# A change to a kernel

A Trainium2 kernel in raw Bass. Each change is traced through the code before it is run; then its result is given, and at the end why.

## The inputs

From the reference program:

~~~python
D_MODEL = 1024
BATCH = 1
SEQ = 512
DEPTH = 1
CHUNK = 64
D_MIX = D_MODEL
HEAD_DIM = 64
N_HEADS_A = 8
N_HEADS_B = 8
D_A = N_HEADS_A * HEAD_DIM
D_B = N_HEADS_B * HEAD_DIM
SG_BLOCK = 128
Q_BLOCK = 128
D_FF = 2816
CONV_W = 3
EPS = 1e-6
D_IN = 2 * D_A + 3 * D_B + N_HEADS_B
D_MIX_2 = D_MODEL
DN_WIDTH = D_MIX_2 // 2
DN_HEAD_K = 128
DN_HEAD_V = 128
DN_HEADS = DN_WIDTH // DN_HEAD_V
CONV_WIDTH = 4
DF_WIDTH = D_MIX_2 - DN_WIDTH
DF_HEAD_QK = 64
DF_HEAD_V = 2 * DF_HEAD_QK
DF_HEADS = DF_WIDTH // DF_HEAD_V
DN_QK = DN_HEADS * DN_HEAD_K
DN_V = DN_HEADS * DN_HEAD_V
DF_QK = DF_HEADS * 2 * DF_HEAD_QK
DF_V = DF_HEADS * DF_HEAD_V
COL_SIZES = (DN_QK, DN_QK, DN_V, DN_V, DN_HEADS, DN_HEADS, DF_QK, DF_QK, DF_V, DF_V)
IN_COLS = sum(COL_SIZES)
COL_OFFSETS = tuple(int(o) for o in np.cumsum(COL_SIZES)[:-1])
_drawn_inputs = setup_inputs
def setup_inputs(seed=0):
    out = dict(first_inputs(seed))
    for name, value in second_inputs(seed + 1).items():
        if name != "x":
            out[name + "_2"] = value
    return out
def setup_inputs(seed=0):
    import zlib
    import numpy as np
    out = dict(_drawn_inputs(seed))
    spreads = {}
    factors = {'norm_mix_g': 2.924,
     'sg_ln_g': 7.09,
     'norm_ffn_g': 4.031,
     'b_conv': 3.631,
     'dn_out_gain_2': 2.917,
     'q_gain_2': 7.882,
     'k_gain_2': 7.853,
     'lambda_q1_2': 6.177,
     'lambda_k1_2': 8.0,
     'df_out_gain_2': 3.71}
    for name, (base, spread) in spreads.items():
        noise = np.random.default_rng([zlib.crc32(name.encode()), seed]).standard_normal(out[name].shape)
        drawn = base * np.exp(spread * noise) if base else spread * noise
        out[name] = __import__('jax').numpy.asarray(drawn.astype(out[name].dtype))
    for name, factor in factors.items():
        out[name] = (out[name] * factor).astype(out[name].dtype)
    return out
~~~

## The kernel

This version passes the check below. Parts that the changes do not touch are left out, as marked.

~~~python
from contextlib import ExitStack
import numpy as np
import concourse.bass as bass
from concourse import mybir
F32 = mybir.dt.float32
F32R = mybir.dt.float32r
ALU = mybir.AluOpType
ACT = mybir.ActivationFunctionType
AX_X = mybir.AxisListType.X
P = 128
T = 512
D = 1024
KC = D // P
NB = T // P
HD = 64
CH = 64
# ... lines 17 to 19 left out
NEG = -1e30
LEVELS = 6
# ... lines 22 to 51 left out
    return _at - n
C_GMIX, C_GFFN, C_GFIN, C_GN2 = (_cols(KC) for _ in range(4))
C_SGG = _cols(4)
C_FCW = _cols(2 * NFF * 3)
C_FCB = _cols(2 * NFF)
C_DCW = _cols(12 * 4)
# ... lines 58 to 65 stand in the diff
    steps += [("W", b), ("W", b + 1)]
    return _spread([[x] for x in steps], fills)
def _quarters(what, units):
    return [(what, (n, part)) for n in units for part in range(4)]
def _merge(a, b):
# ... lines 71 to 73 left out
def _attention(heads, score="A", weigh="D", turn="B", attend="C", ahead=None):
    slots = []
    for n in range(NB * heads + 3):
        slot = []
        if 1 <= n <= NB * heads:
            slot.append((weigh, n - 1))
        if n < NB * heads:
            slot.append((score, n))
        if ahead and n % NB == 2 and n // NB + 1 < heads:
            slot.append((ahead, n // NB + 1))
        values = [(attend, (n - 6) // NB)] if n >= 6 and (n - 6) % NB == 0 else []
        turned = [(turn, n - 2)] if 2 <= n < NB * heads + 2 else []
# ... lines 86 to 91 left out
def _mix1():
    slots = _attention(8, weigh="N", ahead="K")
    def part(a, b, fills):
# ... lines 95 to 98 left out
    return (products(0, 2) + [("K", 0)] + products(2, 3)[:2] + part(0, 8, products(2, 6)[2:])
            + part(8, 16, _merge(products(6, 9), [("ln", (n, b)) for n in range(3) for b in range(NB)]))
            + part(16, 24, products(9, 11)) + part(24, 27, products(11, 12) + [("gelu", 0)])
            + part(27, 30, [("gate", p) for p in range(4)])
            + part(30, 33, [("split", k) for k in range(7)] + partial[:2])
            + part(33, 35, partial[2:5]) + [("split", 7), ("wo", (0, (7, 8)))] + partial[5:6]
            + [("wo", (1, (7, 8)))] + partial[6:7] + [("wo", (2, (7, 8)))] + partial[7:] + [("wo", (3, (7, 8)))])
def step(b, l):
    return (b // 2) * 2 * LEVELS + 2 * l + b % 2
# ... lines 108 to 176 left out
def build(nc, x_t, wstream, params, consts, sgw_t, sgb, out_t):
    with ExitStack() as ctx:
        here = [16512]
        def place(name, shape, dt, at=None):
            size = 4 * int(np.prod(shape[1:]))
            if at is None:
                at = here[0]
                here[0] += (size + 31) // 32 * 32
            return nc.alloc_sbuf_tensor_at(name, shape, dt, offset=at)
# ... lines 186 to 195 left out
        CON = place("CON", [P, NCON], F32)
        PAR = place("PAR", [P, NPAR], F32)
        RB = place("RB", [P, T], F32)
        SM = place("SM", [P, 320], F32)
        IDR = place("IDR", [P, 8], F32R)
        arena = here[0]
        KB = 1024
        MT = place("MT", [P, 8, T], F32, arena)
        KT1 = place("KT1", [P, 4, T], F32, arena + 16 * KB)
        VB = place("VB", [P, NB, 512], F32, arena + 24 * KB)
        P1 = place("P1", [P, 2, PALL], F32, arena + 32 * KB)
        PT1 = place("PT1", [P, NB, T], F32, arena + 42 * KB)
        NCB = place("NCB", [P, 2, T], F32, arena + 50 * KB)
        NCD = place("NCD", [P, 2, T], F32, arena + 54 * KB)
        FR = place("FR", [P, 3, T], F32, arena + 58 * KB)
        FRP = place("FRP", [P, 2, T], F32R, arena + 58 * KB)
        SGW = place("SGW", [P, 8, P], F32, arena + 64 * KB)
        SGB = place("SGB", [P, 4, P], F32, arena + 68 * KB)
        VA = place("VA", [P, NB, 512], F32, arena + 70 * KB)
        SQV = place("SQV", [P, NB, 512], F32, arena + 78 * KB)
        MH = place("MH", [P, KC, T], F32R, arena + 64 * KB)
        ML = place("ML", [P, KC, T], F32R, arena + 80 * KB)
        AH = place("AH", [P, NFF, T], F32R, arena)
        AL = place("AL", [P, NFF, T], F32R, arena + 44 * KB)
        AB = place("AB", [P, 2, T + 2], F32, arena + 88 * KB)
        YC = place("YC", [P, 2, T], F32, arena + 88 * KB + 4128)
        SQ = place("SQ", [P, 2, T], F32, arena + 96 * KB + 96)
        ACC = SQ[:, 1, :]
        assert arena + 100 * KB + 96 <= 229368, arena
        SQB, ACCB = YC[:, 0, :], YC[:, 1, :]
        KT = place("KT", [P, 4, T], F32, arena)
# ... lines 227 to 240 stand in the diff
        R1 = place("R1", [P, T], F32, TR + 5 * KB)
        R2 = place("R2", [P, T], F32, TR + 7 * KB)
        BR = place("BR", [P, T], F32, TR + 11 * KB)
        SQ2 = place("SQ2", [P, 2, T], F32, TR + 13 * KB)
        ZT = place("ZT", [P, 8, T], F32, TR)
        SQO = place("SQO", [P, 2, T], F32, TR + 16 * KB)
        DQ = place("DQ", [P, 4, T], F32, arena + 72 * KB)
        DK = place("DK", [P, 4, T], F32, arena + 80 * KB)
        DV = place("DV", [P, NB, 512], F32, arena + 88 * KB)
        RS = place("RS", [P, T], F32, arena + 96 * KB)
        ST = place("ST", [P, 4, P], F32, arena + 98 * KB)
# ... lines 252 to 258 left out
        XR = place("XR", [P, KC, T], F32, TR)
        PS = [ctx.enter_context(nc.psum_tensor(f"bank{b}", [P, 512], F32)) for b in range(8)]
# ... lines 261 to 269 left out
        COLS = SM[:, 128:192].rearrange("p (b q h) -> p b q h", b=NB, q=4)
        MXA = SM[:, 192:200]
        R1C, SS2C = SM[:, 272:276], SM[:, 276:280]
        GG = SM[:, 280:288]
        L2C = SM[:, 200:232].rearrange("p (t b) -> p t b", b=NB)
# ... lines 275 to 287 stand in the diff
        w_landed = [sem(f"w_landed{s}") for s in range(RING)]
        hi_landed = [sem(f"hi_landed{s}") for s in range(RING)]
        unit_split, unit_done = sem("unit_split"), sem("unit_done")
        stored, x_spilled = sem("stored"), sem("x_spilled")
        sq_made, sq_added, ss_made = sem("sq_made"), sem("sq_added"), sem("ss_made")
# ... lines 293 to 325 left out
        d_made, d_exp, eg_made, kd_made, vbt_made, nt_made, qe_made = (
            sem(n) for n in ("d_made", "d_exp", "eg_made", "kd_made", "vbt_made", "nt_made", "qe_made"))
        y_mm, ym_made, z_mm, xi_made, xt_mm, xt_made = (
            sem(n) for n in ("y_mm", "ym_made", "z_mm", "xi_made", "xt_mm", "xt_made"))
        u_mm, w_mm, uw_made = sem("u_mm"), sem("w_mm"), sem("uw_made")
# ... lines 331 to 344 left out
        def out_tile(t):
            return (DQ, QT)[t // 4][:, t % 4, :]
# ... lines 347 to 380 left out
        def _(pe):
            def three(out, w, x, k, first, last, flip=False):
                (wh, wl), (xh, xl) = w, x
                for n, (a, b) in enumerate(((wh, xh), (wh, xl), (wl, xh))):
                    if flip:
                        a, b = b, a
                    mm = pe.matmul(out, a, b, start=(first and n == 0), stop=(last and n == 2))
                return mm
            def ring(u, blk, n=P):
                s = u % RING
                return HI[:, s, n * blk:n * (blk + 1)], LO[:, s, n * blk:n * (blk + 1)]
            def product(u, g, made, m0, high=GH, low=GL, ks=range(KC), out=None):
                pe.wait_ge(unit_split, u + 1)
                if g >= 2 and out is None:
                    pe.wait_ge(gemm_freed, g - 1)
                if out is None:
# ... lines 397 to 439 left out
            def spread_rms(n, bank=PS[7]):
                pe.wait_ge(rcol_made, n + 1)
                over_rows(bank, lambda b: RCOL[:, b:b + 1].to_broadcast([P, P])).then_inc(rb_mm, 1)
# ... lines 443 to 480 left out
            def turn(n):
# ... lines 482 to 485 left out
                for j in range(i + 1):
                    mm = pe.transpose(PS[4 + n % 2][:, P * j:P * (j + 1)],
                                      P1[:, h % 2, PCOL[i] + P * j:PCOL[i] + P * (j + 1)], IDENT)
# ... lines 489 to 510 left out
            for what, n in MIX1_ORDER:
# ... lines 512 to 516 left out
                elif what == "A":
                    scores(n)
                elif what == "B":
# ... lines 520 to 565 left out
            def rows_to_columns():
                pe.wait_ge(ba_a, 7)
                for b in range(NB):
                    mm = pe.transpose(PS[4][:, P * b:P * (b + 1)], RS[:, P * b:P * (b + 1)], IDENT)
# ... lines 570 to 580 left out
            def spread_norm(t):
# ... lines 582 to 584 left out
                else:
                    pe.wait_ge(gcb_made, 4)
                over_rows(PS[2 + t % 2], lambda b: L2C[:, t, b:b + 1].to_broadcast([P, P])).then_inc(l2_bc, 1)
            def qk_sums(n):
                pe.wait_ge(qn_sq, n + 1)
# ... lines 590 to 595 stand in the diff
                A, B = banks_for(b)
                if b < 2:
                    pe.wait_ge(l2_made, 8)
                    pe.wait_ge(cols_made, 1)
# ... lines 600 to 609 stand in the diff
                pe.wait_ge(cv_s, 12)
                pe.wait_ge(nt_made, b + 1)
                for h in range(4):
                    mm = pe.transpose(A[:, blk(h)], KT[:, h, blk(b)], IDENT)
                mm.then_inc(tk_mm, 1)
                for h in range(4):
                    mm = pe.transpose(B[:, blk(h)], VT[:, h, blk(b)], IDENT)
                mm.then_inc(tv_mm, 1)
            def inverse_y(b, l):
                A = banks_for(b)[0]
                s = b % 2
                if l == 0:
# ... lines 622 to 658 stand in the diff
                pe.wait_ge(uw_made, 2 * (b + 1))
                if i == 0:
                    pe.wait_ge(dpt_freed, 16)
                    pe.wait_ge(dpv_freed, 4)
                for h in range(4):
                    mm = pe.matmul(PS[6][r:r + 64, blk(h)], KT[:, h, P * b + r:P * b + r + 64], ST[:, h, :],
                                   start=True, stop=True)
                mm.then_inc(ws_mm, 1)
            def scan_output(i):
                b, r = i // 2, 64 * (i % 2)
                pe.wait_ge(vn_made, i + 1)
                pe.wait_ge(qe_made, b + 1)
                if i % 2 == 0 and i:
                    pe.wait_ge(od_made, b)
                elif i == 0:
# ... lines 674 to 682 stand in the diff
                                   start=True, stop=True)
                mm.then_inc(kv_mm, 1)
            def df_scores(n):
                h, i = n // NB, n % NB
                pe.wait_ge(qn_made, 8)
                for c in range(2):
                    if n:
                        pe.wait_ge(dexp, 2 * n + c - 1)
                    pe.matmul(PS[c][:, 0:P * (i + 1)], DQ[64 * c:64 * c + 64, h, blk(i)],
                              DK[64 * c:64 * c + 64, h, 0:P * (i + 1)], start=True, stop=True)\
                      .then_inc(ds_mm, 1)
            def df_turn(n):
# ... lines 695 to 699 left out
                for j in range(n % NB + 1):
                    mm = pe.transpose(PS[6][:, blk(j)], P0[:, n % 3, blk(j)], IDENT)
                mm.then_inc(dpt_mm, 1)
            def df_attend(h):
# ... lines 704 to 706 left out
                for j in range(NB):
                    mm = pe.matmul(PS[7][:, P * j:T], DV[:, j, blk(h)], PT2[:, j, P * j:T],
# ... lines 709 to 717 left out
            def spread_out(t):
# ... lines 719 to 721 left out
                over_rows(PS[3 + t % 2], lambda b: OC[:, t, b:b + 1].to_broadcast([P, P])).then_inc(o_bc, 1)
            for what, n in MIX2_ORDER:
# ... lines 724 to 734 left out
                elif what == "kqv":
                    if n:
                        product(U_KQV + n, G_KQV + n, gl_made, 2 * KC)
                    else:
                        spread_rms(2)
                        pe.wait_ge(r1_made, 1)
                        over_rows(PS[6], lambda b: R1C[:, b:b + 1].to_broadcast([P, P])).then_inc(r1_mm, 1)
# ... lines 742 to 756 left out
                elif what == "dfqk":
                    n, part = n
                    if n < 8:
# ... lines 760 to 763 left out
                        product(U_DFQK + n, G_DFQK + n, gl_made, 2 * KC, ks=range(2 * part, 2 * part + 2))
                    if n >= 1 and part == 1:
# ... lines 766 to 782 left out
                elif what == "A":
                    df_scores(n)
                elif what == "B":
# ... lines 786 to 788 left out
                elif what == "z":
                    n, part = n
                    if n == 0:
                        pe.wait_ge(dexp, 32)
                    product(U_Z + n, G_Z + n, gl_made, 2 * KC, ks=range(2 * part, 2 * part + 2))
# ... lines 794 to 802 left out
        def _(act):
            act.dma_start(PAR[:, :], params).then_inc(par_landed, 16)
            act.dma_start(CON[:, 0:K_CAUSAL], consts[:, 0:K_CAUSAL]).then_inc(con_landed, 16)
# ... lines 806 to 815 left out
            def keep_rms(n, bank=PS[7]):
                act.wait_ge(rb_mm, n + 1)
                act.activation(RB[:, :], bank[:, :], ACT.Copy).then_inc(rb_ready, 1)
# ... lines 819 to 825 left out
            act.dma_start(CON[:, K_CAUSAL:NCON], consts[:, K_CAUSAL:NCON]).then_inc(masks_landed, 16)
            act.dma_start(SGW[:, :, :], sgw_t).then_inc(sg_landed, 16)
            for e in range(2):
                act.dma_start(SGB[64 * e:64 * e + 64, :, :],
                              sgb[:, e, :].unsqueeze(0).to_broadcast([64, 4, P])).then_inc(sg_landed, 16)
# ... lines 831 to 833 left out
            for b in range(NB):
                act.activation(VB[:, b, :], PS[2 + b][:, :], ACT.Copy, scale=RCOL[:, b:b + 1]).then_inc(vb_freed, 1)
            act.wait_ge(unit_done, U_VA + 4)
            for b, bank in enumerate((0, 1, 6, 7)):
                act.activation(VA[:, b, :], PS[bank][:, :], ACT.Gelu, scale=RCOL[:, b:b + 1]).then_inc(va_freed, 1)
# ... lines 839 to 846 left out
            act.activation(IDR[:, :], IDENT[:, 0:8], ACT.Copy).then_inc(idr_made, 1)
            act.wait_ge(negc_ready, 1)
            act.activation(FRP[0:8, 0, :], FR[0:8, 2, :], ACT.Copy).then_inc(negc_high, 1)
            for what, h in MIX1_ORDER:
# ... lines 851 to 857 left out
                elif what == "K":
# ... lines 859 to 861 left out
                    act.activation(NCB[:, h % 2, :], PS[7][:, :], ACT.Copy).then_inc(ncb_made, 1)
# ... lines 863 to 871 left out
                elif what == "B":
# ... lines 873 to 876 left out
                    act.activation(PT1[:, 0:i + 1, P * i:P * (i + 1)],
                                   PS[4 + n % 2][:, 0:P * (i + 1)].rearrange("p (j c) -> p j c", c=P),
                                   ACT.Copy).then_inc(pt_freed, 1)
# ... lines 880 to 883 left out
                elif what == "split":
# ... lines 885 to 888 left out
                    act.activation(MH[:, h, :], MT[:, h, :], ACT.Copy).then_inc(mh_made, 1)
# ... lines 890 to 895 left out
            def feed_forward(i, tt):
# ... lines 897 to 905 left out
                act.activation(AH[:, bass.ds(t, 1), :], YC[:, 0:1, :], ACT.Copy).then_inc(ah_made, 1)
# ... lines 907 to 927 left out
            act.activation(RB[:, :], PS[7][:, :], ACT.Copy).then_inc(rb_ready, 1)
            def rows(stage):
# ... lines 930 to 937 left out
                else:
# ... lines 939 to 943 left out
                    act.activation(RSP[0:4, 0, :], RS[0:4, :], ACT.Copy).then_inc(g_high, 1)
            def tile_of(t):
                return (KT, QT, VT)[t // 4][:, t % 4, :]
            for what, n in MIX2_ORDER:
# ... lines 948 to 952 left out
                elif what == "kqv":
                    act.wait_ge(gemm_freed, G_KQV + n + 1)
                    act.activation(tile_of(n), CB[:, n % 2, 3:T + 3], ACT.Copy,
# ... lines 956 to 963 left out
                elif what in ("cols", "cols3"):
                    for h in range(3) if what == "cols" else (3,):
                        act.wait_ge(gcb_mm, h + 1)
                        act.activation(EG[:, h, :], PS[(2, 3, 7, 2)[h]][:, :], ACT.Copy).then_inc(gcb_made, 1)
# ... lines 968 to 971 left out
                elif what == "dfv" and n == KC - 1:
                    act.wait_ge(rcol_made, 3)
                    act.wait_ge(unit_done, U_DFV + 4)
                    for b, bank in enumerate((0, 1, 6, 7)):
                        act.activation(DV[:, b, :], PS[bank][:, :], ACT.Copy, scale=RCOL[:, b:b + 1])\
# ... lines 977 to 983 left out
                elif what == "dfqk":
                    m, part = n[0] - 1, n[1]
                    if m < 0:
                        continue
                    if part == 0:
# ... lines 989 to 995 left out
                    elif part == 2:
# ... lines 997 to 1002 left out
                elif what == "decay":
                    act.wait_ge(d_made, n + 1)
                    act.activation(AQK[:, n, :, :], AQK[:, n, :, :], ACT.Exp).then_inc(d_exp, 1)
                    if n == NB - 1:
                        act.activation(EG[:, :, :], EG[:, :, :], ACT.Exp).then_inc(eg_made, 1)
# ... lines 1008 to 1014 stand in the diff
                    act.activation(VT[:, :, P * n:P * (n + 1)], heads(PS[2 + 2 * (n % 2)][:, :]), ACT.Copy)\
                       .then_inc(uw_made, 1)
                    act.wait_ge(w_mm, n + 1)
                    act.activation(KT[:, :, P * n:P * (n + 1)], heads(PS[3 + 2 * (n % 2)][:, :]), ACT.Copy)\
                       .then_inc(uw_made, 1)
                elif what == "sb" and n % 2 == 1:
                    act.wait_ge(ot_mm, n + 1)
                    act.activation(QT[:, :, CH * (n - 1):CH * (n + 1)], heads(PS[2][:, :]), ACT.Copy)\
                       .then_inc(od_made, 1)
                elif what == "A":
                    h, i = n // NB, n % NB
# ... lines 1026 to 1035 left out
                elif what == "B":
# ... lines 1037 to 1040 left out
                    act.activation(PT2[:, 0:i + 1, P * i:P * (i + 1)],
                                   PS[6][:, 0:P * (i + 1)].rearrange("p (j c) -> p j c", c=P),
                                   ACT.Copy).then_inc(dpt_freed, 1)
                elif what == "C":
                    act.wait_ge(dpv_mm, n + 1)
                    act.activation(DQ[:, n, :], PS[7][:, :], ACT.Copy).then_inc(dpv_freed, 1)
# ... lines 1047 to 1059 left out
                elif what == "or":
                    tiles = slice(4 * n, 4 * n + 4)
# ... lines 1062 to 1065 left out
                elif what == "oh":
                    act.wait_ge(o_made, n + 1)
                    if n < 4:
                        act.wait_ge(dpv_mm, 4)
                        act.wait_ge(dw_made, 16)
                        act.activation(FH[:, n, :], out_tile(n), ACT.Copy).then_inc(fh_made, 1)
# ... lines 1072 to 1076 left out
        def _(dve):
            chain = [0]
            def then(ins):
                chain[0] += 1
                ins.then_inc(v_chain, 1)
                dve.wait_ge(v_chain, chain[0])
# ... lines 1083 to 1086 left out
            def low(src, k, n, gain=None):
                dve.wait_ge(gh_made, KC * n + k + 1)
                if gain is None:
                    dve.tensor_tensor(GL[:, k, :], src, GH[:, k, :].bitcast(F32), ALU.subtract).then_inc(gl_made, 1)
                else:
                    dve.scalar_tensor_tensor(GL[:, k, :], src, gain, GH[:, k, :].bitcast(F32),
                                             ALU.mult, ALU.subtract).then_inc(gl_made, 1)
# ... lines 1094 to 1110 left out
            def ring_low(u):
                dve.wait_ge(hi_landed[u % RING], 16 * (u // RING + 1))
                dve.wait_ge(w_landed[u % RING], 16 * (u // RING + 1))
                dve.tensor_tensor(LO[:, u % RING, :], RAW[:, u % RING, :], HI[:, u % RING, :].bitcast(F32),
                                  ALU.subtract).then_inc(unit_split, 1)
# ... lines 1116 to 1129 left out
            def over_group(col):
                return col.unsqueeze(2).to_broadcast([P, 8, HD])
            def layer_norm(stage, b):
                groups = VA[:, b, :].rearrange("p (h d) -> p h d", d=HD)
                mean, deviation = LNS[:, 8 * b:8 * b + 8], LNV[:, 8 * b:8 * b + 8]
                if stage == 0:
                    dve.wait_ge(va_freed, b + 1)
                    then(dve.tensor_reduce(mean, groups, AX_X, ALU.add))
                    then(dve.tensor_scalar(mean, mean, 1.0 / HD, None, ALU.mult))
                    dve.tensor_tensor(groups, groups, over_group(mean), ALU.subtract).then_inc(ln_centered, 1)
# ... lines 1140 to 1143 left out
                else:
                    dve.wait_ge(ln_root, 1)
                    then(dve.reciprocal(deviation, deviation))
# ... lines 1147 to 1179 left out
            for what, n in MIX1_ORDER:
# ... lines 1181 to 1192 left out
                elif what == "K":
                    dve.wait_ge(ncb_made, n + 1)
                    then(dve.tensor_tensor(heads(NCD[:, n % 2, :]), heads(NCB[:, n % 2, :]),
                                           CAUSAL[:, 384:512].unsqueeze(1).to_broadcast([P, 4, P]), ALU.add))
                elif what == "A":
# ... lines 1198 to 1205 left out
                elif what == "gate":
                    dve.wait_ge(gate_mm, n + 1)
                    dve.wait_ge(gelu_made, n + 1)
                    then(dve.scalar_tensor_tensor(heads(SQV[:, n, :]), heads(PS[n % 2][:, :]), par(C_SGG + n),
                                                  SGB[:, n, :].unsqueeze(1).to_broadcast([P, 4, P]),
                                                  ALU.mult, ALU.add))
                    dve.tensor_tensor(MT[:, n, :], MT[:, n, :], SQV[:, n, :], ALU.mult).then_inc(gated, 1)
                elif what == "split":
                    dve.wait_ge(mh_made, n + 1)
                    dve.tensor_tensor(ML[:, n, :], MT[:, n, :], MH[:, n, :].bitcast(F32), ALU.subtract)\
# ... lines 1216 to 1225 left out
            then(dve.memset(AB[:, :, 0:2], 0.0))
            c0 = chain[0]
            with dve.Fori(0, NFF // 2) as i:
                for tt in range(2):
                    t = 2 * i + tt
                    for gv in range(2):
# ... lines 1232 to 1235 left out
                        dve.tensor_tensor(LO[:, slot, :], RAW[:, slot, :], HI[:, slot, :].bitcast(F32),
                                          ALU.subtract).then_inc(unit_split, 1)
# ... lines 1238 to 1254 left out
                    dve.tensor_tensor(AL[:, bass.ds(t, 1), :], YC[:, 0:1, :], AH[:, bass.ds(t, 1), :].bitcast(F32),
                                      ALU.subtract).then_inc(al_made, 1)
# ... lines 1257 to 1282 left out
            then(dve.tensor_tensor(SS2C, PS[7][:, NB:2 * NB], R1C, ALU.mult))
            dve.tensor_tensor(SS2C, SS2C, R1C, ALU.mult).then_inc(ms_made, 1)
            dve.wait_ge(rms_made, 3)
            then(dve.reciprocal(RCOL, RCOL))
            dve.tensor_tensor(RCOL, RCOL, R1C, ALU.mult).then_inc(rcol_made, 1)
            dve.wait_ge(rb_ready, 3)
            def rows(stage):
# ... lines 1290 to 1292 left out
                else:
                    dve.wait_ge(ba_a, 4)
                    dve.wait_ge(ba_v, 2)
                    then(dve.tensor_scalar(R1[0:4, :], R1[0:4, :], 0.0, None, ALU.max))
                    then(dve.tensor_tensor(R1[0:4, :], R1[0:4, :], R2[0:4, :], ALU.add))
                    then(dve.tensor_scalar(R1[0:4, :], R1[0:4, :], EA[0:4, :], -1.0, ALU.mult, ALU.mult))
                    for c in range(T // CH):
                        last = dve.tensor_tensor_scan(RS[0:4, CH * c:CH * (c + 1)], ONES[0:4, 0:CH],
                                                      R1[0:4, CH * c:CH * (c + 1)], 0.0, ALU.mult, ALU.add)
                    last.then_inc(ba_v, 1)
                    dve.wait_ge(ba_v, 3)
                    rows_by_chunk = RS[0:4, :].rearrange("p (c n) -> p c n", n=CH)
                    dve.tensor_tensor(R1[0:4, :].rearrange("p (c n) -> p c n", n=CH),
                                      rows_by_chunk[:, :, CH - 1:CH].to_broadcast([4, T // CH, CH]),
                                      rows_by_chunk, ALU.subtract).then_inc(ba_v, 1)
            def tile_of(t):
                return (KT, QT, VT)[t // 4][:, t % 4, :]
            def over_head(col):
                return col.unsqueeze(2).to_broadcast([P, 4, P])
# ... lines 1312 to 1324 stand in the diff
                dve.tensor_tensor(AQK[:, b, :, :], B, AQK[:, b, :, :], ALU.mult).then_inc(nt_made, 1)
            def block_inputs(b):
                s = b % 2
                A, B = (heads(PS[n + 2 * s][:, :]) for n in (2, 3))
                cols = slice(P * b, P * (b + 1))
                dve.wait_ge(tk_mm, b + 1)
                dve.tensor_tensor(KBE[:, s, :, :], A, over_head(COLS[:, b, 2, :]), ALU.mult)
                dve.tensor_tensor(KDEC[:, b, :, :], A, over_head(COLS[:, b, 3, :]), ALU.mult).then_inc(kd_made, 1)
                dve.wait_ge(tv_mm, b + 1)
                dve.tensor_tensor(VBT[:, s, :, :], B, over_head(COLS[:, b, 1, :]), ALU.mult).then_inc(vbt_made, 1)
                dve.wait_ge(eg_made, 1)
                dve.tensor_tensor(QT[:, :, cols], QT[:, :, cols], EG[:, :, cols], ALU.mult).then_inc(qe_made, 1)
            def masked_y(b, l):
# ... lines 1338 to 1354 stand in the diff
                dve.wait_ge(qn_rc, 2 * m + 2)
                dve.scalar_tensor_tensor(tile, tile, par(C_QG if m % 2 == 0 else C_KG), QNR[:, :],
                                         ALU.mult, ALU.mult).then_inc(qn_made, 1)
            def masked_max(n, c):
                h, i = n // NB, n % NB
# ... lines 1360 to 1363 left out
            def difference(n):
# ... lines 1365 to 1368 left out
                then(dve.reciprocal(rc, SU[:, h % 2, 2 * i:2 * i + 2]))
                p = P0[:, n % 3, 0:w]
                dve.tensor_scalar(p, p, rc[:, 0:1], None, ALU.mult)
                then(dve.tensor_scalar(S1[:, 0:1], rc[:, 1:2], NEGLAM, None, ALU.mult))
                dve.scalar_tensor_tensor(p, PB[:, 0:w], S1[:, 0:1], p, ALU.mult, ALU.add).then_inc(dw_made, 1)
            for what, n in MIX2_ORDER:
                if what == "ring":
                    ring_low(n)
                elif what == "lam":
                    dve.wait_ge(g_high, 1)
                    dve.tensor_tensor(RSP[0:4, 1, :], RS[0:4, :], RSP[0:4, 0, :].bitcast(F32), ALU.subtract)\
                       .then_inc(g_split, 1)
                    dve.wait_ge(lam_exp, 1)
                    dve.scalar_tensor_tensor(NEGLAM, LE[:, 1:2], -LAMBDA_INIT, LE[:, 0:1],
                                             ALU.add, ALU.subtract).then_inc(lam_made, 1)
# ... lines 1384 to 1386 left out
                elif what == "ba":
# ... lines 1388 to 1390 left out
                    then(dve.memset(CB[:, :, 0:3], 0.0))
                elif what == "rows":
                    rows(n)
                elif what == "kqv":
                    evacuate(G_KQV + n, U_KQV + n, CB[:, n % 2, 3:T + 3])
                    dve.wait_ge(cv_a, n + 1)
                    for j in (2, 1, 0):
                        tap = dve.scalar_tensor_tensor(tile_of(n), CB[:, n % 2, j:T + j], par(C_DCW + 4 * n + j),
                                                       tile_of(n), ALU.mult, ALU.add)
                        if j:
                            then(tap)
# ... lines 1402 to 1407 left out
                elif what == "cols":
                    dve.wait_ge(cols_mm, 1)
                    dve.memset(ST[:, :, :], 0.0).then_inc(st_made, 1)
                    then(dve.tensor_copy(COLS, PS[4][:, :].rearrange("p (b q r) -> p b q r", b=NB, q=4)[:, :, :, 0:4]))
                    then(dve.tensor_scalar(COLS[:, :, 1, :], COLS[:, :, 1, :], 1.0, None, ALU.add))
                    then(dve.reciprocal(COLS[:, :, 1, :], COLS[:, :, 1, :]))
                    dve.tensor_tensor(COLS[:, :, 2, :], COLS[:, :, 2, :], COLS[:, :, 1, :], ALU.mult)\
# ... lines 1415 to 1421 left out
                elif what == "dfqk":
                    n, part = n
                    if n >= 1 and part >= 2:
                        half = slice(256 * (part - 2), 256 * (part - 1))
                        dve.wait_ge(qn_rt, n)
                        dve.reciprocal(QNR[:, half], QNR[:, half]).then_inc(qn_rc, 1)
                    if n >= 1 and part == 3:
                        normalise_qk(n - 1)
                    if n < 8 and part == 3:
# ... lines 1431 to 1441 left out
                elif what == "sa":
# ... lines 1443 to 1445 left out
                    new = VT[r:r + 64, :, P * b:P * (b + 1)]
                    dve.tensor_tensor(new, new, heads(PS[6][r:r + 64, :]), ALU.subtract).then_inc(vn_made, 1)
                elif what == "sb":
# ... lines 1449 to 1451 left out
                    for h in range(4):
                        last = dve.scalar_tensor_tensor(ST[:, h, :], ST[:, h, :],
                                                        EG[:, h, CH * (n + 1) - 1:CH * (n + 1)],
                                                        PS[7][:, P * h:P * (h + 1)], ALU.mult, ALU.add)
                    last.then_inc(st_made, 1)
                elif what == "A":
# ... lines 1458 to 1466 left out
                elif what == "or":
                    tiles = slice(4 * n, 4 * n + 4)
                    dve.wait_ge(o_rt, n + 1)
                    dve.reciprocal(OC[:, tiles, :], OC[:, tiles, :]).then_inc(o_rc, 1)
                elif what == "og":
# ... lines 1472 to 1474 left out
                    then(dve.scalar_tensor_tensor(o, o, par(C_DFG if n < 4 else C_DNG), ZT[:, n, :],
# ... lines 1476 to 1478 left out
                elif what == "ol":
                    dve.wait_ge(o_made, n + 1)
                    if n < 4:
                        dve.wait_ge(fh_made, n + 1)
                        dve.tensor_tensor(FL[:, n, :], out_tile(n), FH[:, n, :].bitcast(F32), ALU.subtract)\
                           .then_inc(fl_made, 1)
                    else:
                        dve.wait_ge(gh_made, 3 * KC + n - 3)
                        dve.tensor_tensor(GL[:, n, :], out_tile(n), GH[:, n, :].bitcast(F32), ALU.subtract)\
# ... lines 1488 to 1493 left out
                    ring_low(U_WO2 + RING + m)
def _constants():
    con = np.zeros((P, NCON), np.float32)
    i = np.arange(P)
    con[:, K_ID:K_ID + P] = i[:, None] == i[None, :]
# ... lines 1499 to 1509 stand in the diff
    return w.reshape(k // P, P, n // P, P).transpose(2, 1, 0, 3).reshape(n // P, P, 1024)
def _moving(w):
    return w.reshape(4, 2, P, 512).transpose(0, 2, 1, 3).reshape(4, P, 1024)
def _padded(parts):
    out = np.zeros((D, P), np.float32)
    for at, w in parts:
        out[:, at:at + w.shape[1]] = w
    return _tiles(out)
def _stream(i):
# ... lines 1519 to 1522 left out
    qk = np.stack([_tiles(q), _tiles(k)], 1).reshape(8, P, 1024)
    tiles = {"qk": qk, "u": _tiles(u)}
    fqk = np.stack([_tiles(fq), _tiles(fk)], 1).reshape(8, P, 1024)
    up = i["w_up"][0]
    up = np.stack([_tiles(up[:, :FF]), _tiles(up[:, FF:])], 1).reshape(2 * NFF, P, 1024)
    down = i["w_down"][0].reshape(NFF, P, KC, P).transpose(2, 0, 1, 3)
    down = down.reshape(NFF, 8, P, P).transpose(0, 2, 1, 3).reshape(NFF, P, 1024)
    units = [_moving(vb), _moving(va), _padded([(0, w_in[:, 2560:2568])]),
             np.stack([tiles[what][n] for what, n in MIX1_UNITS]), _tiles(i["w_out"][0]),
             up, down, _padded([(0, w_in2[:, 2052:2056]), (32, w_in2[:, 2048:2052])]),
             _tiles(dk), _tiles(dq), _tiles(dv), _moving(fv), fqk, _tiles(fz), _tiles(dz),
             _tiles(np.roll(i["w_out_2"][0], -512, 0))]
    s = np.concatenate(units)
    assert s.shape[0] == UNITS
    return np.ascontiguousarray(s.reshape(UNITS // 2, 2, P, 1024).transpose(0, 2, 1, 3).reshape(UNITS // 2, P, 2048))
def _parameters(i):
    p = np.zeros((P, NPAR), np.float32)
# ... lines 1540 to 1562 left out
def kernel(**inputs):
    import concourse.bacc as bacc
    from concourse.bass_utils import run_bass_kernel_spmd
    i = {name: np.asarray(v) for name, v in inputs.items()}
    arrays = {
        "x_t": np.ascontiguousarray(i["x"][0].T),
# ... lines 1569 to 1571 left out
        "sgw_t": np.ascontiguousarray(i["sg_w"][0].transpose(2, 0, 1)),
        "sgb": np.ascontiguousarray(i["sg_b"][0].reshape(4, 2, P)),
# ... lines 1574 to 1579 left out
    return np.ascontiguousarray(r.results[0]["out_t"].T)[None]
~~~

## The check

Each version is built for the chip and then run in the instruction-level simulator with its race detector on. The run must end, and the outputs must be finite and agree with the reference within bounds. A version can fail by a data race, a semaphore race, a deadlock, NaN or inf, wrong values, a read of memory that it has not written, or a refusal by the build. The simulator fills memory that was never written with NaN and refuses most reads of bytes that still belong to an earlier tile.

## Change 1, to the kernel above

~~~diff
--- before.py
+++ after.py
@@ -58,8 +58,8 @@
 C_FB, C_ALOG, C_DTB, C_DNG, C_QG, C_KG, C_DFG = (_cols(1) for _ in range(7))
 C_LAM = _cols(4)
 NPAR = _at
-K_ID, K_ONE, K_HALF, K_CAUSAL, K_GNEG, K_LV = 0, 128, 256, 384, 896, 1024
-NCON = K_LV + 128 * LEVELS
+K_ID, K_ONE, K_HALF, K_CAUSAL, K_GNEG, K_IDC, K_LV = 0, 128, 256, 384, 896, 960, 1024
+NCON = K_LV + CH * LEVELS
 def _prepare(b, fills):
     steps = [(what, x) for what in ("T1", "T2") for x in (b, b + 1)]
     steps += [(what, (x, l)) for l in range(LEVELS) for what in ("Y", "Z", "X") if l or what != "Z" for x in (b, b + 1)]
@@ -227,14 +227,14 @@
         QT = place("QT", [P, 4, T], F32, arena + 8 * KB)
         VT = place("VT", [P, 4, T], F32, arena + 16 * KB)
         EG = place("EG", [P, 4, T], F32, arena + 24 * KB)
-        AQK = place("AQK", [P, NB, 4, P], F32, arena + 32 * KB)
+        AQK = place("AQK", [P, NB, 4, CH], F32, arena + 32 * KB)
         KDEC = place("KDEC", [P, NB, 4, P], F32, arena + 40 * KB)
         TR = arena + 48 * KB
         RSP = place("RSP", [P, 2, T], F32R, TR + 17 * KB)
-        NT = place("NT", [P, 2, 4, P], F32, TR)
-        XI = place("XI", [P, 2, 4, P], F32, TR + 4 * KB)
-        XT = place("XT", [P, 2, 4, P], F32, TR + 8 * KB)
-        YM = place("YM", [P, 2, 4, P], F32, TR + 12 * KB)
+        NT = place("NT", [P, 2, 4, CH], F32, TR)
+        XI = place("XI", [P, 2, 4, CH], F32, TR + 4 * KB)
+        XT = place("XT", [P, 2, 4, CH], F32, TR + 8 * KB)
+        YM = place("YM", [P, 2, 4, CH], F32, TR + 12 * KB)
         KBE = place("KBE", [P, 2, 4, P], F32, TR + 16 * KB)
         VBT = place("VBT", [P, 2, 4, P], F32, TR + 20 * KB)
         CB = place("CB", [P, 2, T + 4], F32, TR)
@@ -275,13 +275,16 @@
         OC = SM[:, 232:264].rearrange("p (t b) -> p t b", b=NB)
         IDENT, ONES, HALF = (CON[:, c:c + P] for c in (K_ID, K_ONE, K_HALF))
         CAUSAL = CON[:, K_CAUSAL:K_CAUSAL + 512]
-        GNEG = CON[:, K_GNEG:K_GNEG + P]
+        GNEG = CON[:, K_GNEG:K_GNEG + CH]
+        IDC = CON[:, K_IDC:K_IDC + CH]
         def level_mask(l):
-            return CON[:, K_LV + P * l:K_LV + P * (l + 1)]
+            return CON[:, K_LV + CH * l:K_LV + CH * (l + 1)]
         def par(c, n=1, p0=0, p1=P):
             return PAR[p0:p1, c:c + n]
         def heads(ap):
             return ap.rearrange("p (h c) -> p h c", h=4)
+        def chunked(bank):
+            return heads(bank[:, 0:4 * CH])
         x_landed = [sem(f"x_landed{k}") for k in range(KC)]
         par_landed, con_landed, masks_landed = sem("par_landed"), sem("con_landed"), sem("masks_landed")
         sg_landed = sem("sg_landed")
@@ -590,6 +593,19 @@
                 pe.matmul(bank_of(G_DFQK + n)[:, :], HALF, SQD[:, :], start=True, stop=True).then_inc(qn_mm, 1)
             def blk(b):
                 return slice(P * b, P * (b + 1))
+            def cut(h):
+                return slice(CH * h, CH * (h + 1))
+            def rows_of(c):
+                return slice(CH * c, CH * (c + 1))
+            def chunk(b, c):
+                return slice(P * b + CH * c, P * b + CH * (c + 1))
+            def by_chunk(out, left, right):
+                for h in range(4):
+                    for c in range(2):
+                        r = rows_of(c)
+                        mm = pe.matmul(out[r, cut(h)], left[r, h, :], IDC[r, :] if right is None else right[r, h, :],
+                                       start=True, stop=True)
+                return mm
             def banks_for(b):
                 return (PS[2 + 2 * (b % 2)], PS[3 + 2 * (b % 2)])
             def block_products(b):
@@ -600,10 +616,14 @@
                 else:
                     pe.wait_ge(uw_made, 2 * (b - 1))
                 for h in range(4):
-                    mm = pe.matmul(A[:, blk(h)], KT[:, h, blk(b)], KT[:, h, blk(b)], start=True, stop=True)
+                    for c in range(2):
+                        mm = pe.matmul(A[rows_of(c), cut(h)], KT[:, h, chunk(b, c)], KT[:, h, chunk(b, c)],
+                                       start=True, stop=True)
                 mm.then_inc(g_mm, 1)
                 for h in range(4):
-                    mm = pe.matmul(B[:, blk(h)], KT[:, h, blk(b)], QT[:, h, blk(b)], start=True, stop=True)
+                    for c in range(2):
+                        mm = pe.matmul(B[rows_of(c), cut(h)], KT[:, h, chunk(b, c)], QT[:, h, chunk(b, c)],
+                                       start=True, stop=True)
                 mm.then_inc(aq_mm, 1)
             def token_major(b):
                 A, B = banks_for(b)
@@ -622,37 +642,30 @@
                     pe.wait_ge(kd_made, b + 1)
                 else:
                     pe.wait_ge(xi_made, step(b, l - 1) + 1)
-                for h in range(4):
-                    if l == 0:
-                        mm = pe.transpose(A[:, blk(h)], NT[:, s, h, :], IDENT)
-                    else:
-                        mm = pe.matmul(A[:, blk(h)], NT[:, s, h, :], XI[:, s, h, :], start=True, stop=True)
-                mm.then_inc(y_mm, 1)
+                by_chunk(A, NT[:, s, :, :], XI[:, s, :, :] if l else None).then_inc(y_mm, 1)
             def inverse_z(b, l):
                 s = b % 2
                 pe.wait_ge(ym_made, step(b, l) + 1)
                 pe.wait_ge(xt_made, step(b, l - 1) + 1)
-                for h in range(4):
-                    mm = pe.matmul(banks_for(b)[1][:, blk(h)], XT[:, s, h, :], YM[:, s, h, :], start=True, stop=True)
-                mm.then_inc(z_mm, 1)
+                by_chunk(banks_for(b)[1], XT[:, s, :, :], YM[:, s, :, :]).then_inc(z_mm, 1)
             def inverse_x(b, l):
                 pe.wait_ge(xi_made, step(b, l) + 1)
                 if l == 0:
                     pe.wait_ge(vbt_made, b + 1)
-                for h in range(4):
-                    mm = pe.transpose(banks_for(b)[1][:, blk(h)], XI[:, b % 2, h, :], IDENT)
-                mm.then_inc(xt_mm, 1)
+                by_chunk(banks_for(b)[1], XI[:, b % 2, :, :], None).then_inc(xt_mm, 1)
             def solve(b):
                 A, B = banks_for(b)
                 s = b % 2
                 pe.wait_ge(xt_made, step(b, LEVELS - 1) + 1)
                 pe.wait_ge(vbt_made, b + 1)
                 for h in range(4):
-                    mm = pe.matmul(A[:, blk(h)], XT[:, s, h, :], VBT[:, s, h, :], start=True, stop=True)
-                mm.then_inc(u_mm, 1)
-                for h in range(4):
-                    mm = pe.matmul(B[:, blk(h)], KBE[:, s, h, :], XT[:, s, h, :], start=True, stop=True)
-                mm.then_inc(w_mm, 1)
+                    for c in range(2):
+                        r = rows_of(c)
+                        w = pe.matmul(B[:, P * h + CH * c:P * h + CH * (c + 1)], KBE[r, s, h, :], XT[r, s, h, :],
+                                      start=True, stop=True)
+                        u = pe.matmul(A[r, blk(h)], XT[r, s, h, :], VBT[r, s, h, :], start=True, stop=True)
+                w.then_inc(w_mm, 1)
+                u.then_inc(u_mm, 1)
             def scan_state(i):
                 b, r = i // 2, 64 * (i % 2)
                 pe.wait_ge(st_made, i + 1)
@@ -674,9 +687,9 @@
                     pe.wait_ge(uw_made, 8)
                 for h in range(4):
                     o = PS[2][:, P * h + r:P * h + r + 64]
-                    mm = pe.matmul(o, ST[:, h, :], QT[:, h, CH * i:CH * (i + 1)], start=(r == 0 and h == 0), stop=False)
-                    if r:
-                        mm = pe.matmul(PS[2][:, blk(h)], VT[:, h, blk(b)], AQK[:, b, h, :], start=False, stop=(h == 3))
+                    pe.matmul(o, ST[:, h, :], QT[:, h, CH * i:CH * (i + 1)], start=(r == 0 and h == 0), stop=False)
+                    mm = pe.matmul(o, VT[r:r + 64, h, blk(b)], AQK[r:r + 64, b, h, :], start=False,
+                                   stop=(r == 64 and h == 3))
                 mm.then_inc(ot_mm, 1)
                 for h in range(4):
                     mm = pe.matmul(PS[7][:, blk(h)], KDEC[r:r + 64, b, h, :], VT[r:r + 64, h, blk(b)],
@@ -1008,7 +1021,7 @@
                 elif what == "X":
                     b, l = n
                     act.wait_ge(xt_mm, step(b, l) + 1)
-                    act.activation(XT[:, b % 2, :, :], heads(PS[3 + 2 * (b % 2)][:, :]), ACT.Copy)\
+                    act.activation(XT[:, b % 2, :, :], chunked(PS[3 + 2 * (b % 2)]), ACT.Copy)\
                        .then_inc(xt_made, 1)
                 elif what == "W":
                     act.wait_ge(u_mm, n + 1)
@@ -1312,13 +1325,16 @@
             def block_decays(b):
                 dve.wait_ge(gcb_made, 4)
                 dve.wait_ge(cols_made, 1)
-                then(dve.tensor_tensor(AQK[:, b, :, :], EG[:, :, P * b:P * (b + 1)], over_head(COLS[:, b, 0, :]),
-                                       ALU.subtract))
-                dve.tensor_tensor(AQK[:, b, :, :], AQK[:, b, :, :], GNEG.unsqueeze(1).to_broadcast([P, 4, P]),
+                for c in range(2):
+                    r = slice(CH * c, CH * (c + 1))
+                    part = dve.tensor_tensor(AQK[r, b, :, :], EG[r, :, P * b + CH * c:P * b + CH * (c + 1)],
+                                             COLS[r, b, 0, :].unsqueeze(2).to_broadcast([CH, 4, CH]), ALU.subtract)
+                then(part)
+                dve.tensor_tensor(AQK[:, b, :, :], AQK[:, b, :, :], GNEG.unsqueeze(1).to_broadcast([P, 4, CH]),
                                   ALU.add).then_inc(d_made, 1)
             def block_products(b):
                 s = b % 2
-                A, B = (heads(PS[n + 2 * s][:, :]) for n in (2, 3))
+                A, B = (chunked(PS[n + 2 * s]) for n in (2, 3))
                 dve.wait_ge(d_exp, b + 1)
                 dve.wait_ge(aq_mm, b + 1)
                 dve.tensor_tensor(NT[:, s, :, :], A, AQK[:, b, :, :], ALU.mult)
@@ -1338,17 +1354,17 @@
                 A = PS[2 + 2 * (b % 2)]
                 dve.wait_ge(y_mm, step(b, l) + 1)
                 for h in range(4):
-                    last = dve.scalar_tensor_tensor(YM[:, b % 2, h, :], A[:, P * h:P * (h + 1)],
+                    last = dve.scalar_tensor_tensor(YM[:, b % 2, h, :], A[:, CH * h:CH * (h + 1)],
                                                     COLS[:, b, 1, h:h + 1], level_mask(l), ALU.mult, ALU.mult)
                 last.then_inc(ym_made, 1)
                 if l == 0:
                     dve.wait_ge(ym_made, step(b, l) + 1)
-                    dve.tensor_tensor(XI[:, b % 2, :, :], IDENT.unsqueeze(1).to_broadcast([P, 4, P]),
+                    dve.tensor_tensor(XI[:, b % 2, :, :], IDC.unsqueeze(1).to_broadcast([P, 4, CH]),
                                       YM[:, b % 2, :, :], ALU.subtract).then_inc(xi_made, 1)
             def next_inverse(b, l):
                 dve.wait_ge(z_mm, (b // 2) * 2 * (LEVELS - 1) + 2 * (l - 1) + b % 2 + 1)
                 dve.wait_ge(xi_made, step(b, l - 1) + 1)
-                dve.tensor_tensor(XI[:, b % 2, :, :], XI[:, b % 2, :, :], heads(PS[3 + 2 * (b % 2)][:, :]),
+                dve.tensor_tensor(XI[:, b % 2, :, :], XI[:, b % 2, :, :], chunked(PS[3 + 2 * (b % 2)]),
                                   ALU.subtract).then_inc(xi_made, 1)
             def normalise_qk(m):
                 tile = (DQ if m % 2 == 0 else DK)[:, m // 2, :]
@@ -1499,11 +1515,12 @@
     con[:, K_ONE:K_ONE + P] = 1.0
     con[:, K_HALF:K_HALF + P] = i[:, None] // HD == i[None, :] // HD
     con[:, K_CAUSAL + 384:K_CAUSAL + 512] = np.where(i[None, :] <= i[:, None], 0.0, NEG)
-    same = i[:, None] // CH == i[None, :] // CH
-    con[:, K_GNEG:K_GNEG + P] = np.where(same & (i[:, None] <= i[None, :]), 0.0, NEG)
+    row, col = i[:, None] % CH, i[None, :CH]
+    con[:, K_GNEG:K_GNEG + CH] = np.where(row <= col, 0.0, NEG)
+    con[:, K_IDC:K_IDC + CH] = row == col
     for l in range(LEVELS):
-        pair = i[:, None] >> (l + 1) == i[None, :] >> (l + 1)
-        con[:, K_LV + P * l:K_LV + P * (l + 1)] = pair & ((i[:, None] >> l & 1) == 1) & ((i[None, :] >> l & 1) == 0)
+        pair = row >> (l + 1) == col >> (l + 1)
+        con[:, K_LV + CH * l:K_LV + CH * (l + 1)] = pair & ((row >> l & 1) == 1) & ((col >> l & 1) == 0)
     return con
 def _tiles(w):
     k, n = w.shape
~~~

### Trace

1. Hunks in order.
 - Constants: `K_IDC` = 960 is new; `NCON` becomes 1024 + 64·6 = 1408 (was 1792).
 - Placement: AQK, NT, XI, XT, YM have a last dimension of CH = 64.
 - Views: GNEG and `level_mask` are 64 wide; IDC and `chunked` are new.
 - PE helpers: `cut`, `rows_of`, `chunk`, `by_chunk`.
 - PE `block_products`: two column halves per head, into banks A and B.
 - PE inverse steps use `by_chunk`; `solve` splits by chunk and interleaves w with u.
 - PE `scan_output`: a 64-row product with AQK at every i, into PS[2].
 - ACT "X": reads `chunked(...)`.
 - DVE: decays, products, masks, XI in 64 columns.
 - Host: `_constants` masks.

2. Constants. GNEG takes columns 896..959, IDC 960..1023, levels 1024..1407; there is no overlap. `row <= col` with `row = i % 64` gives the old mask inside each chunk. The level masks go up to `>> 6`, and bits 0..5 decide them, so reducing indices mod 64 keeps the within-chunk values. IDC is an identity stacked twice. CON shrinks by 1536 bytes and later offsets move down by a multiple of 32.

3. Who writes IDC before the PE reads it? The columns belong to `act.dma_start(CON[:, K_CAUSAL:NCON], ...)`, counted by `masks_landed`; IDENT came in the earlier `con_landed` load. The PE now reads IDC first in `inverse_y(b, 0)`, after `kd_made`. That increment comes from the DVE, after `block_decays` has read GNEG and mix 1's "K" has read CAUSAL, both from the same load. The DVE's wait itself is among left-out lines, but those reads already needed it; the order passes to the PE through `kd_made`.

4. Placement. NT is 2·4·64·4 = 2048 bytes at TR, XI the same at TR + 4 KB, and so on; AQK is 4096 bytes at 32 KB. Each now occupies a prefix of its former area, so no new overlap arises.

5. Decays. For c = 1, r = 64..127: `AQK[r, b]` is [64, 4, 64], `EG[r, :, P*b+64 : P*b+128]` is [64, 4, 64], and the COLS slice broadcasts from [64, 4]. All operands start at 64, so the Vector quadrant hazard is not met. Only the second instruction gets `then`; is the first half visible to the GNEG add? The Trainium skill's VectorE page warns that a plain same-engine read after write may be stale, but says an intervening DVE op also removes the staleness. Here the c = 1 op intervenes and its semaphore is awaited. Both halves are written, giving all 128 rows and 64 columns before Exp. Masked entries get about -1e30 and go to 0.

6. PE block products. For b = 0, h = 3, c = 1: out `A[64:128, 192:256]`, both inputs KT columns 64..127, K = 128, M = N = 64. Eight writes cover every partition of columns 0..255. `chunked` reads exactly [P, 4, 64] from them. `start=True` clears bits on two quadrants only and nothing accumulates there.

7. `by_chunk`. For c = 1, left is `NT[64:128, h, :]`, right `IDC[64:128, :]` or `XI[64:128, h, :]`, out `A[64:128, cut(h)]`: row and column tile (64, 64), legal starts. With IDC the result is NT transposed per chunk; otherwise NT.T @ XI, the diagonal blocks of the old product. Can c = 0 and c = 1 collide, being different row tiles in one bank? Their outputs occupy quadrants 0-1 and 2-3. The skill's PSUM page puts the measured row-tile collision at one bank × quadrant, and calls each bank in each partition a separate RAM. The quadrants are disjoint, so that condition is not met.

8. `solve`. `w` has K = 64 and writes all 128 partitions of B, from row tile 0 and then 64. That would be the dangerous pair if adjacent. The issue order is w(c0), u(c0), w(c1), u(c1), then w(c0) of the next head. u(c0) uses rows 0..63, just as w(c0) does, so it must follow w(c0) through those rows; matmuls start and finish in program order. w(c1) and u(c0) write B and A. u(c0) and u(c1) go to A in disjoint quadrants. From u(c1) to the next w(c0) the same separation holds. The two writes to B from different row tiles always have a matmul of the first row tile in between.

9. `solve` values and signals. B columns P·h + 64c get KBE[r].T @ XT[r], 128 × 64; A[r, blk(h)] gets XT[r].T @ VBT[r], 64 × 128. All of A and B are written, which the full-bank ACT copies in "W" read. `w.then_inc` attaches to the last w although u was issued after it; each is the last writer of its bank. ACT awaits `u_mm` then `w_mm`, both of which are reached. Entry waits `xt_made` and `vbt_made` remain, covering the last reader of B and, via xi, z and ym, of A.

10. `scan_output`, i = 0: h = 0 starts with `start=True` on columns 0..63, clearing bits for the whole bank in four quadrants. The AQK product then adds at the same columns. h = 1 writes columns 128..191 with clear bits, so it overwrites, then adds. i = 1: columns 64..127 and so on are still clear, so they overwrite, then add. i = 2 starts again after `od_made`. No second clear falls inside an open sum.

11. Are VT and AQK ready at even i, where they are newly read? `vn_made >= i + 1` covers VT[0:64] of block b for i = 2b. `qe_made >= b + 1` follows the DVE's final AQK product. Rows 64..127 of VT, changed later by the DVE, are not read at even i. Both operands start at r. The K = 128 product before each 64-row one uses all rows, so they share rows and cannot run side by side. `ot_mm` still rises once per i.

12. DVE inverse. `masked_y` reads A columns 64h..64h+63, with level masks [P, 64]. XI is IDC minus YM, all [P, 4, 64]. `next_inverse` and ACT "X" read `chunked` of the odd bank, fully written by `by_chunk`. Step counts are unchanged: one increment per call.

13. Weighing. Every cut drops only entries that the masks made zero. The riskiest new access is the pair of w products from two row tiles into all quadrants of B; the line `u = pe.matmul(A[r, blk(h)], XT[r, s, h, :], ...)` between them closes it. IDC on the PE is next, closed through `kd_made`. No fault was found, and the forecast is a pass; what remains is row-tile bank handling stricter than per quadrant.

Verdict before the run: it passes the check (chance of passing: 83 in 100).

### Result

The version failed with a data race.

~~~text
PsumBankConflict: PSUM bank conflict (core 0): PE WRITE(bank3) and the earlier PE WRITE(bank3) both use PSUM bank 3, partitions 0-31, and nothing orders them: the earlier instruction is PE instruction #3509 and engine PE is only synchronized with PE instructions through #3494. PSUM collision: two Tensor Engine matmuls from different row tiles (stationary operands at SBUF partitions 0 and 64, tiling mode 64x128) write the same PSUM bank quadrant (partitions 0-127 and 0-127) without ordering. The PE array runs different row tiles of one tiling mode concurrently; on trn2 this is NRT error 1004 (PSUM_COLLISION) at 4 or more fp32 columns per matmul and silently wrong sums at 1-2 columns.
Prior Instruction I-3909 :  PE Matmult wait:S[vbt_made]>=1 out=[dt.float32@bank3_set:[[512, 128], [1, 64]]] in=[dt.float32@XT_89_set:[[512, 64], [1, 64]], dt.float32@KBE_91_set:[[1024, 64], [1, 128]]] start_tensor_calc=True stop_tensor_calc=True tile_size=(64, 128) tile_position=(0, 0) 
Current Instruction I-3911 :  PE Matmult out=[dt.float32@bank3_set+64:[[512, 128], [1, 64]]] in=[dt.float32@XT_89_set+32768:[[512, 64], [1, 64]], dt.float32@KBE_91_set+65536:[[1024, 64], [1, 128]]] start_tensor_calc=True stop_tensor_calc=True tile_size=(64, 128) tile_position=(64, 0) 
~~~

## Trying a fix

In `solve(0)`, B is bank 3. I-3909 is the w product of h = 0, c = 0, at tile (0, 0); I-3911 is w for c = 1, at tile (64, 0), 64 columns on. Both have tile size (64, 128) and write all 128 partitions. The new c loop splits the old K = 128 product into these two row tiles. The u between them writes A and is no completion wait, so step 8's separation orders nothing for the detector. Every head repeats the pair in both directions. A repair must have PE wait for all c = 0 w products before any c = 1 one. Running c outermost needs one such wait per block, on `w_mm`. In `scan_output` the row tile of the 64-row products is constant within one i, and successive i are likely ordered through `st_made`; u and `by_chunk` keep disjoint quadrants.

~~~diff
--- before.py
+++ after.py
@@ -659,11 +659,13 @@
                 pe.wait_ge(xt_made, step(b, LEVELS - 1) + 1)
                 pe.wait_ge(vbt_made, b + 1)
-                for h in range(4):
-                    for c in range(2):
-                        r = rows_of(c)
+                for c in range(2):
+                    r = rows_of(c)
+                    if c:
+                        pe.wait_ge(w_mm, 2 * b + 1)
+                    for h in range(4):
                         w = pe.matmul(B[:, P * h + CH * c:P * h + CH * (c + 1)], KBE[r, s, h, :], XT[r, s, h, :],
                                       start=True, stop=True)
                         u = pe.matmul(A[r, blk(h)], XT[r, s, h, :], VBT[r, s, h, :], start=True, stop=True)
-                w.then_inc(w_mm, 1)
+                    w.then_inc(w_mm, 1)
                 u.then_inc(u_mm, 1)
             def scan_state(i):
@@ -1028,5 +1030,5 @@
                     act.activation(VT[:, :, P * n:P * (n + 1)], heads(PS[2 + 2 * (n % 2)][:, :]), ACT.Copy)\
                        .then_inc(uw_made, 1)
-                    act.wait_ge(w_mm, n + 1)
+                    act.wait_ge(w_mm, 2 * (n + 1))
                     act.activation(KT[:, :, P * n:P * (n + 1)], heads(PS[3 + 2 * (n % 2)][:, :]), ACT.Copy)\
                        .then_inc(uw_made, 1)
~~~

The last c = 0 w raises `w_mm` to 2b + 1, and matmuls finish in program order, so PE's wait covers all four. The second increment makes 2b + 2, which ACT now awaits. PE waits only for its own earlier work, so no cycle arises. The risks are a left-out reader of `w_mm` with the old count, and `scan_output`, where 128-row and 64-row products share PS[2] and have not yet been checked. Neither looks likely. Chance of passing: 84 in 100.

The patched version passed the check.

The run confirms that the race is gone and that the doubled `w_mm` count harms no left-out wait; the `scan_output` row tiles passed too, though their order through `st_made` rests on left-out lines. On a chip the patched version was not run. The patch cures the fault. Two sentences before the run say too much. The reverse pair, c = 1 and then the next head's c = 0, occurs three times per block, since the last head has no next. A repair need not hold every c = 1 `w` product behind all four of c = 0: a wait at each change of row tile would also order them, and running c outermost leaves one such change. The patch gives up any overlap of the c = 0 `w` products with the c = 1 `w` and `u` products. No other place to mend shows.

## Why change 1 failed

The deciding rule is in the message and in the Trainium skill's PSUM page: different row tiles of one tiling mode may not write one bank × quadrant together, and software must order them. Before the change each head's `KBE`/`XT` product was one K = 128 matmul over all rows, so bank B had no second row tile. On a chip the page reports error 1004 at four or more columns; these have 64, so harm is likely if they overlap (not run).

The trace in hindsight. Step 8 went wrong. It found the dangerous pair, then closed it: "The two writes to B from different row tiles always have a matmul of the first row tile in between." It assumed that u(c0), sharing rows 0..63 with w(c0), keeps w(c0) apart from w(c1). Program order of start and finish does not by itself keep two row tiles apart: the skill's TensorE page shows different row tiles starting about 4 ns apart. In the failing version the printed `solve` had no semaphore wait between `w` for c = 0 and c = 1, which showed the fault; the patched version puts one there.

Step 13 repeated that closure as the line that settles the riskiest access. Step 7's quadrant argument for `by_chunk` holds.

To carry over. When a contraction is cut into row tiles, list the bank and quadrants that each tile writes; two row tiles of one tiling mode that write one bank × quadrant need between them a semaphore wait on the earlier write's completion, direct or through another engine, or an explicit drain. A matmul to another bank that stands between them is no such wait.
